# A change to a kernel

A Trainium2 kernel in Tile for eight cores. Each change is traced through the code before it is run; then its result is given, and at the end why.

## The inputs

From the reference program:

~~~python
D_MODEL = 1024
BATCH = 1
SEQ = 1024
DEPTH = 2
GRID_W = 64
CTX_LEN = 256
N_EVEN = (DEPTH + 1) // 2
N_ODD = DEPTH // 2
EPS = 1e-6
NA_HEADS = 8
NA_DH = 64
NA_W = NA_HEADS * NA_DH
NA_WIN_R = 8
NA_WIN_C = 16
DN_HEADS = 4
DN_DK = 128
DN_DV = 128
DN_QK_W = DN_HEADS * DN_DK
DN_W = DN_HEADS * DN_DV
DN_CONV_W = 2 * DN_QK_W + DN_W
DN_CONV = 5
DN_CHUNK = 64
MIX0_W = NA_W + DN_W
OFF_DN = 3 * NA_W
OFF_AB = OFF_DN + DN_CONV_W
OFF_Z = OFF_AB + 4 * DN_HEADS
IN0_W = OFF_Z + MIX0_W
HY_W = D_MODEL
HY_ORDER = 2
HY_DIRS = 2
HY_CONV = 3
HY_EMB = 33
HY_BANDS = (HY_EMB - 1) // 2
HY_FFN = 64
HY_TARGET = 1e-2
HY_DECAY_MIN = math.log(HY_TARGET) / 1.5
HY_DECAY_MAX = math.log(HY_TARGET) / 0.3
IN1_W = (HY_ORDER + 1) * HY_W + HY_W
kernel_name = 'hybrid_na_gdn_hyena_prefix_dit'
~~~

The reference program's inputs, by name, type and shape, before any split over the cores:

~~~text
x: bfloat16 [1, 1024, 1024]
c: bfloat16 [1, 1024]
ctx: bfloat16 [1, 256, 1024]
c_ctx: bfloat16 [1024]
e_norm_g: bfloat16 [1, 1024]
e_mod_w: bfloat16 [1, 1024, 3072]
e_mod_b: bfloat16 [1, 3072]
e_w_in: bfloat16 [1, 1024, 4112]
e_na_rpb: bfloat16 [1, 8, 15, 31]
e_dn_conv: bfloat16 [1, 5, 1536]
e_dn_a_log: bfloat16 [1, 2, 4]
e_dn_dt_bias: bfloat16 [1, 2, 4]
e_dn_norm_g: bfloat16 [1, 128]
e_w_out: bfloat16 [1, 1024, 1024]
o_norm_g: bfloat16 [1, 1024]
o_mod_w: bfloat16 [1, 1024, 3072]
o_mod_b: bfloat16 [1, 3072]
o_w_in: bfloat16 [1, 1024, 4096]
o_hy_conv: bfloat16 [1, 3, 3072]
o_ffn_w1: bfloat16 [1, 33, 64]
o_ffn_b1: bfloat16 [1, 64]
o_ffn_f1: bfloat16 [1, 64]
o_ffn_w2: bfloat16 [1, 64, 64]
o_ffn_b2: bfloat16 [1, 64]
o_ffn_f2: bfloat16 [1, 64]
o_ffn_w3: bfloat16 [1, 64, 4096]
o_hy_skip: bfloat16 [1, 2, 1024]
o_w_out: bfloat16 [1, 1024, 1024]
final_norm_g: bfloat16 [1024]
~~~

## The kernel

This version passes the check below. Parts that the changes do not touch are left out, as marked.

~~~python
import math
import numpy as np
from ml_dtypes import bfloat16
import concourse.bass as bass
from concourse import mybir
F32 = mybir.dt.float32
BF = mybir.dt.bfloat16
AF = mybir.ActivationFunctionType
OP = mybir.AluOpType
# ... lines 10 to 16 stand in the diff
def input_shard_spec():
    return {
        "e_mod_w": (None, None, ALL8),
        "e_mod_b": (None, ALL8),
        "o_mod_w": (None, None, ALL8),
        "o_mod_b": (None, ALL8),
        "e_na_rpb": (None, ALL8, None, None),
    }
def _constants():
# ... lines 26 to 41 left out
    for eo in (0, 1):
        for fn in (np.cos, np.sin):
            for kt in range(4):
                kk = kt * 128 + p
# ... lines 46 to 57 left out
    lm = []
    for lev in range(7):
# ... lines 60 to 62 left out
    c0 = np.clip(c - 8, 0, 48)
# ... lines 64 to 72 left out
    sel = np.zeros((8, 128, 2))
# ... lines 74 to 82 left out
    dec = np.abs(np.linspace(math.log(1e-2) / 1.5, math.log(1e-2) / 0.3, 1024))
    win = np.exp(-t * dec[None, :])
    o = np.zeros((8, 128, 8, 128))
    for core in range(8):
        for eo in (0, 1):
# ... lines 88 to 91 left out
def kernel(tc, ins, outs):
    nc = tc.nc
    ver, act, gps, pe, sp = nc.vector, nc.scalar, nc.gpsimd, nc.tensor, nc.sync
    C = {n: nc.inline_tensor(v, name="cst_" + n) for n, v in _constants().items()}
    cnt = [0]
    def nm(s):
        cnt[0] += 1
        return f"{s}{cnt[0]}"
    def dump(name, ap, dtype=BF):
        if not DEBUG:
            return
        t = nc.dram_tensor("dbg_" + name, list(ap.shape), dtype)
        DBG.append(name)
        nc.sync.dma_start(out=t[:], in_=ap)
    spid = nc.sync.partition_id()
    sh = nc.sync.snap(spid // 2)
    sd = nc.sync.snap(spid % 2)
# ... lines 109 to 112 left out
    with es:
        P0 = es.enter_context(tc.sbuf_pool(name="P0", bufs=1))
        psp = es.enter_context(tc.psum_pool(name="psp", bufs=6))
        pss = es.enter_context(tc.psum_pool(name="pss", bufs=1))
        def PS(cols=512, dt=F32, parts=128):
            return psp.tile([parts, cols], dt, name=nm("ps"), tag="ps")
        def T(pool, shape, dt=BF, name="t", **kw):
            return pool.tile(shape, dt, name=nm(name), **kw)
        def bcm(ap2, n):
            return ap2.unsqueeze(1).broadcast_to([ap2.shape[0], n, ap2.shape[1]])
        def bcl(ap2, n):
            return ap2.unsqueeze(2).broadcast_to([ap2.shape[0], ap2.shape[1], n])
        ck = T(P0, [128, 1856], name="ck")
        dirc = T(P0, [128, 512], name="dirc")
        sel = T(P0, [128, 2], name="sel")
        rows = T(P0, [62, 128], name="rows")
        cols = T(P0, [128, 62], F32, name="cols")
        ones = T(P0, [128, 128], name="ones")
        epst = T(P0, [128, 1], F32, name="epst")
        lnq = T(P0, [128, 1], F32, name="lnq")
        nhalf = T(P0, [128, 16], F32, name="nhalf")
        qsc = T(P0, [128, 1], F32, name="qsc")
        scal = T(P0, [128, 2], name="scal")
        ngd = T(P0, [128, 128], name="ngd")
        fing = T(P0, [128, 1024], name="fing")
        xown = T(P0, [128, 1024], name="xown")
        zs = T(P0, [128, 1024], name="zs")
        snd = T(P0, [128, 8, 192], name="snd")
        rcv = T(P0, [128, 8, 192], name="rcv")
        allm_e = T(P0, [128, 8, 6], F32, name="allme")
# ... lines 143 to 151 stand in the diff
        early = ExitStack()
# ... lines 153 to 222 stand in the diff
        cvec = T(P0, [128, 8, 2], name="cvec")
        act.activation(cvec[:].rearrange("p k o -> p o k"), cols[:, 0:16].rearrange("p (o k) -> p o k", o=2), AF.Silu)
        mm = T(P0, [128, 3, 2], F32, name="mm")
        pm = PS(8)
        for j in range(3):
            for k in range(8):
                pe.matmul(pm[:, 2 * j:2 * j + 2], modw[:, k, j * 128:(j + 1) * 128], cvec[:, k, :], start=k == 0, stop=k == 7)
        ver.tensor_tensor(mm[:], pm[:, 0:6].rearrange("p (j o) -> p j o", o=2), bcl(cols[:, 32:35], 2), OP.add)
        with tc.collective(replica_groups=G8, shared_outs=[allm_e[:]], sems=1) as cc:
            (r,) = cc.sems
# ... lines 233 to 270 stand in the diff
        pads = [T(PE_, [128, PADW], name="pad") for _ in range(3)]
        for t in pads:
            gps.memset(t[:, 0:2], 0.0)
            gps.memset(t[:, 258:262], 0.0)
            gps.memset(t[:, 1286:1288], 0.0)
# ... lines 276 to 284 stand in the diff
        def proj(mi, piece):
            o0, w0 = MT[mi]
            c0, n, w, o = piece
            ps = PS(512)
# ... lines 289 to 295 stand in the diff
                c0, n, w, o = piece
# ... lines 297 to 303 stand in the diff
                ps = PS(512)
                b0 = 0 if c0 == 0 else c0 + 4
# ... lines 306 to 312 stand in the diff
                if mi == 0:
# ... lines 314 to 325 stand in the diff
            pe.transpose(pt[:, k * 128:(k + 1) * 128], xn[:, k * 128:(k + 1) * 128], ident)
        for k in range(8):
            ver.tensor_scalar(hown[:, k, :], pt[:, k * 128:(k + 1) * 128], sce[:, k, 0:1], ame[:, k, 0:1], OP.mult, OP.add)
        for n in range(2):
            ps = PS(512)
            for k in range(8):
                pe.matmul(ps[:], hown[:, k, :], wz[:, k, n * 512:(n + 1) * 512], start=k == 0, stop=k == 7)
# ... lines 333 to 358 stand in the diff
                pe.transpose(pt[:, (n - lo) * 128:(n - lo + 1) * 128], src[:, n * 128:(n + 1) * 128], ident)
            v = pt[:, 0:(hi - lo) * 128].rearrange("p (n f) -> p n f", f=128)
            if sl is not None:
                v = v[:, :, sl[0]:sl[1]]
            return v
        for lo, hi in ((0, 5), (5, 10)):
# ... lines 365 to 417 stand in the diff
            ps = PS(512)
            w = (j1 - j0) * 64
            pe.matmul(ps[:, 0:w], flip, rpq[:, j0:j1, :].rearrange("p j c -> p (j c)"), start=True, stop=True)
            for par in range(2):
                hs = slice(par * 64, par * 64 + 64)
                ver.tensor_tensor(TB[hs, j0 + par:j1 + par, :], ps[hs, 0:w].rearrange("p (j c) -> p j c", c=64), bcm(vmask[hs, :], j1 - j0), OP.mult)
        gps.tensor_tensor(TB[:], TB[:], bcm(nmask, 16), OP.add)
        gps.tensor_tensor(TBm[:], TB[:, 3:12, :].rearrange("p j c -> p (j c)"), rmask, OP.add)
        dump("TB", TB[:])
        pg = PS(32)
        for q, lh in enumerate((U, SU, ones[:])):
            pe.matmul(pg[:, 10 * q:10 * q + 10], lh, gb[:], start=True, stop=True)
        eg3 = T(PD, [128, 3, 10], F32, name="eg3")
        act.activation(eg3[:].rearrange("p a b -> p (a b)"), pg[:, 0:30], AF.Exp)
        beg = T(PD, [128, 10], F32, name="beg")
        ver.tensor_tensor(beg[:], beta[:], eg3[:, 0, :], OP.mult)
        gSU = T(PD, [128, 10, 128], name="gSU")
# ... lines 435 to 447 stand in the diff
        for lo, hi in groups:
            w = (hi - lo) * 128
            ps = PS(512)
            pe.matmul(ps[:, 0:w], U, gSU[:, lo:hi, :], start=True, stop=False)
            pe.matmul(ps[:, 0:w], ident, bcm(SM, hi - lo), start=False, stop=True)
            act.activation(E[:, lo:hi, :].rearrange("p n j -> p (n j)"), ps[:, 0:w], AF.Exp)
            ps = PS(512)
            for n in range(lo, hi):
                pe.matmul(ps[:, (n - lo) * 128:(n - lo + 1) * 128], kTn[:, n * 128:(n + 1) * 128], kTn[:, n * 128:(n + 1) * 128], start=True, stop=True)
# ... lines 457 to 459 left out
        qe = T(PD, [128, 8, 128], name="qe")
        for lo, hi in ((0, 4), (4, 8)):
            ps = PS(512)
            for n in range(lo, hi):
                s = slice((n - lo) * 128, (n - lo + 1) * 128)
                pe.matmul(ps[:, s], gSU[:, n + 2, :], U, start=True, stop=False)
                pe.matmul(ps[:, s], ident, IM, start=False, stop=True)
            et = PR.tile([128, 512], BF, name=nm("et"), tag="et")
            act.activation(et[:], ps[:], AF.Exp)
            ps = PS(512)
            for n in range(lo, hi):
                pe.matmul(ps[:, (n - lo) * 128:(n - lo + 1) * 128], kTn[:, (n + 2) * 128:(n + 3) * 128], qTn[:, n * 128:(n + 1) * 128], start=True, stop=True)
            ver.tensor_tensor(Aq[:, lo:hi, :].rearrange("p n j -> p (n j)"), ps[:], et[:], OP.mult)
            ps = PS(512)
            for n in range(lo, hi):
# ... lines 475 to 481 stand in the diff
        Xm = T(PD, [128, 10, 128], name="Xm")
        def flat(t, lo, hi):
# ... lines 484 to 514 stand in the diff
        uw = T(PD, [128, 10, 256], name="uw")
        AT = T(PD, [128, 10, 128], name="AT")
        Mt = T(PD, [128, 8, 128], name="Mt")
        for n0 in range(0, 10, 2):
            ps = PS(512)
            for n in (n0, n0 + 1):
                pe.matmul(ps[:, (n - n0) * 256:(n - n0 + 1) * 256], Rm[:, n, :], VK[:, n, :], start=True, stop=True)
            act.copy(uw[:, n0:n0 + 2, :].rearrange("p n j -> p (n j)"), ps[:])
        for lo, hi in groups:
# ... lines 524 to 530 left out
        for lo, hi in ((0, 4), (4, 8)):
# ... lines 532 to 540 left out
        for m in range(9):
            c1 = 1 - m if m < 2 else 11 - m
            off = nc.tensor.snap(td * ((c1 - m) * 128) + m * 128)
# ... lines 544 to 550 left out
        for lo, hi in ((0, 4), (4, 8)):
            ps = PS(512)
            for n in range(lo, hi):
                s = slice((n - lo) * 128, (n - lo + 1) * 128)
                off = nc.tensor.snap(td * ((7 - 2 * n) * 128) + (2 + n) * 128)
# ... lines 556 to 559 left out
        for i in range(8):
# ... lines 561 to 563 left out
            S = pss.tile([128, 1024], F32, name=nm("S"), tag="S")
# ... lines 565 to 591 left out
            if inter:
                act.copy(PT[0:64, 768:896], pt[0:64, 768:896])
            po = PS(64)
            for b in range(4):
                pe.matmul(po[:, 0:64], PT[:, b * 128:(b + 1) * 128], Vn[:, 2 + kt0 + b, :], start=b == 0, stop=False)
            for b in range(2):
                pe.matmul(po[:, 0:64], PT[:, (4 + b) * 128:(5 + b) * 128], Vn[:, b, :], start=False, stop=(b == 1 and not inter))
            if inter:
# ... lines 600 to 647 stand in the diff
            gps.tensor_tensor(hh[:, b].rearrange("p q c -> p (q c)"), hh[:, b].rearrange("p q c -> p (q c)"), hrb[:], OP.mult)
        hv = hh[:].rearrange("p b (o d) c -> p b o d c", o=2)
        ha = T(PD, [128, 8, 256], name="ha")
        hb = T(PD, [128, 8, 256], name="hb")
        for o in range(2):
            gps.tensor_tensor(ha[:, :, o * 128:(o + 1) * 128], hv[:, :, o, 0, :], hv[:, :, o, 1, :], OP.add)
            gps.tensor_tensor(hb[:, :, o * 128:(o + 1) * 128], hv[:, :, o, 1, :], hv[:, :, o, 0, :], OP.subtract)
        ver.tensor_tensor(ha[0:1, 0, :], ha[0:1, 0, :], hsk[:].rearrange("p q c -> p (q c)"), OP.add)
        dump("ha", ha[:]); dump("hb", hb[:])
        gv = gspec[:]
        for ty in range(2):
# ... lines 659 to 663 left out
            src = ha if ty == 0 else hb
            for kp in range(2):
# ... lines 666 to 673 left out
                ob = PR.tile([128, 512], F32, name=nm("ob"), tag="ob")
                act.copy(ob[:], pst[1][:])
                e_ = pst[0][:].rearrange("p (k o c) -> p k o c", k=2, o=2)
                o_ = ob[:].rearrange("p (k o c) -> p k o c", k=2, o=2)
                for o in range(2):
                    ver.tensor_tensor(gv[:, o, ty, 2 * kp:2 * kp + 2, :], e_[:, :, o, :], o_[:, :, o, :], OP.add)
                    if ty == 0:
                        ver.tensor_tensor(gv[:, o, 2, 2 * kp:2 * kp + 2, :], e_[:, :, o, :], o_[:, :, o, :], OP.subtract)
                    else:
# ... lines 683 to 691 stand in the diff
                ps = PS(512)
# ... lines 693 to 705 stand in the diff
            cc.wait_inc(r, 16, acquire=[rcv[:]])
# ... lines 707 to 714 stand in the diff
        ver.tensor_tensor(dn[:], rv[:, :, 0, 64:192], rv[:, :, 1, 64:192], OP.add)
        mix = T(PH, [128, 1024], name="mix")
        ver.tensor_tensor(mix[:, 0:512].rearrange("p (r f) -> p r f", r=8), rcv[:, :, 0:64], zs[:, 0:512].rearrange("p (r f) -> p r f", r=8), OP.mult)
        ssd = T(PH, [128, 4], F32, name="ssd")
        rsd = T(PH, [128, 4], F32, name="rsd")
        for h in range(4):
            junk = PQ.tile([128, 128], BF, name=nm("jk"), tag="jk")
            act.activation(junk[:], dn[:, h, :], AF.Square, accum_out=ssd[:, h:h + 1])
# ... lines 723 to 733 left out
        for n in range(2):
# ... lines 735 to 739 left out
            junk = PQ.tile([128, 512], BF, name=nm("jk2"), tag="jk2")
# ... lines 741 to 754 left out
        with tc.collective(replica_groups=G8, shared_outs=[hall[:]], sems=1) as cc:
            (r,) = cc.sems
            cc.remote_dma_broadcast_einops(hall[:].rearrange("p r k t -> p r (k t)"), h2[:].rearrange("p k t -> p (k t)"), remote_sem=r, repeat="R p f -> S p R f")
            cc.wait_inc(r, 16, acquire=[hall[:]])
# ... lines 759 to 781 left out
        cur = ug[0]
        for o in range(2):
# ... lines 784 to 830 left out
            if o == 0:
                cur = z
# ... lines 833 to 835 left out
        with tc.collective(replica_groups=G8, shared_outs=[yr[:]], sems=1) as cc:
            (r,) = cc.sems
            cc.remote_dma_broadcast_einops(yr[:], yn[:], remote_sem=r, rearrange="R p S f -> S p R f")
            cc.wait_inc(r, 16, acquire=[yr[:]])
        x2 = T(PH, [128, 1024], F32, name="x2")
        for n in range(2):
# ... lines 842 to 846 left out
            junk = PQ.tile([128, 512], BF, name=nm("jk3"), tag="jk2")
# ... lines 848 to 851 left out
        ob = T(PH, [128, 1024], name="ob")
        ver.scalar_tensor_tensor(ob[:], x2[:], rs2[:], fing[:], OP.mult, OP.mult)
        fin = hall[:].rearrange("p r k t -> p r (k t)")
        with tc.collective(replica_groups=G8, shared_outs=[hall[:]], sems=1) as cc:
            (r,) = cc.sems
            cc.remote_dma_broadcast_einops(fin, ob[:], remote_sem=r, repeat="R p f -> S p R f")
            cc.wait_inc(r, 16, acquire=[hall[:]])
        sp.dma_start(out=outs[0][0].rearrange("(r p) n -> p r n", p=128), in_=fin)
~~~

## The check

Each version is built for the chip and then run in the instruction-level simulator with its race detector on. The run must end, and the outputs must be finite and agree with the reference within bounds. A version can fail by a data race, a semaphore race, a deadlock, NaN or inf, wrong values, a read of memory that it has not written, or a refusal by the build. The simulator fills memory that was never written with NaN and refuses most reads of bytes that still belong to an earlier tile. Tile gives a tile its slot at its first write; tiles of one tag take their slots in the order in which the code first writes them, while other ready work may be reordered; a deadlock over slots is found when the kernel is built. The race detector takes semaphore waits and drains, with what follows from them, as order. Queue order serves between TensorE's matmuls and transposes, except in the row-tile case below; on another engine it does not order a compute instruction's write after an earlier compute instruction's read, whatever the distance. It also counts as data races, when nothing orders them, two engines on one PSUM bank and 32-partition quadrant, reads included; two matmuls from different row tiles of one tiling mode into one bank and quadrant; and two Pool instructions in which different Q7 cores both read or both write the same 16 partitions, the cores being counted from each operand's start partition. A wait on an engine's compute instruction covers its earlier compute instructions. Most reads of SBUF or PSUM bytes last written under another tensor's name are refused, padding included.

## Change 1, to the kernel above

~~~diff
--- before.py
+++ after.py
@@ -10,7 +10,7 @@
 AX = mybir.AxisListType
 EPS = 1e-6
 NEG = -30000.0
-DEBUG = False
+DEBUG = True
 DBG = []
 ALL8 = ("core_a", "core_b", "hbm")
 G8 = [list(range(8))]
@@ -143,9 +143,9 @@
         allm_o = T(P0, [128, 8, 3], F32, name="allmo")
         wout = T(P0, [128, 8, 1024], name="wout")
         owin = T(P0, [128, 8, 512], name="owin")
-        owout = T(P0, [128, 8, 1024], name="owout")
         gspec = T(P0, [128, 2, 4, 4, 128], name="gspec")
         dghy = T(P0, [128, 9, 128], name="dghy")
+        hh = T(P0, [128, 8, 4, 128], name="hh")
         ident = ck[:, 0:128]
         U, SU, SM, IM = (dirc[:, q * 128:(q + 1) * 128] for q in range(4))
         PN = es.enter_context(tc.sbuf_pool(name="PN", bufs=1))
@@ -153,70 +153,99 @@
         PE_ = early.enter_context(tc.sbuf_pool(name="PE_", bufs=1))
         PW = early.enter_context(tc.sbuf_pool(name="PW", bufs=2))
         modw = T(PE_, [128, 8, 384], name="modw")
-        modw2 = T(PE_, [128, 8, 384], name="modw2")
         xT = T(PE_, [128, 8, 1280], name="xT")
         wlat = T(PE_, [128, 8, 592], name="wlat")
         wctx = T(PE_, [128, 8, 592], name="wctx")
         wz = T(PE_, [128, 8, 1024], name="wz")
         def pk(ap):
             return ap.rearrange("(k p) n -> p k n", p=128)
+        win = pk(ins["e_w_in"][0])
+        feats = T(PE_, [33, 1024], name="feats")
+        fw1 = T(PE_, [33, 64], name="fw1")
+        fw2 = T(PE_, [64, 64], name="fw2")
+        fw3 = T(PE_, [64, 4, 128], name="fw3")
+        fv = T(PE_, [64, 4], name="fv")
+        dec = T(PE_, [128, 8, 128], name="dec")
+        hsk = T(P0, [1, 2, 128], name="hsk")
+        xc = [T(PE_, [128, 1024], name="xc") for _ in range(2)]
+        xts = [xc[0][:], xc[1][:]] + [wz[:, k, :] for k in range(8)]
+        def ldx(n):
+            src = ins["ctx"][0, n * 128:(n + 1) * 128, :] if n < 2 else ins["x"][0, (n - 2) * 128:(n - 1) * 128, :]
+            sp.dma_start(out=xts[n], in_=src)
+        def ldw(o0, w0, src):
+            sp.dma_start(out=wlat[:, :, o0:o0 + w0], in_=win[:, :, src])
         sp.dma_start(out=rows[0:8, :], in_=ins["c"][:, :].rearrange("o (k p) -> (o k) p", p=128))
         sp.dma_start(out=rows[8:16, :], in_=ins["c_ctx"][:].rearrange("(k p) -> k p", p=128))
-        act.dma_start(out=ck[:], in_=C["ck"][:, :])
+        act.dma_start(out=ck[:, 0:128], in_=C["ck"][:, 0:128])
         act.dma_start(out=rows[16:24, :], in_=ins["e_norm_g"][:, :].rearrange("o (k p) -> (o k) p", p=128))
         act.dma_start(out=rows[24:32, :], in_=ins["o_norm_g"][:, :].rearrange("o (k p) -> (o k) p", p=128))
-        sp.dma_start(out=rows[32:35, :], in_=ins["e_mod_b"][:, :].rearrange("o (k p) -> (o k) p", p=128))
-        sp.dma_start(out=rows[35:38, :], in_=ins["o_mod_b"][:, :].rearrange("o (k p) -> (o k) p", p=128))
+        act.dma_start(out=rows[32:35, :], in_=ins["e_mod_b"][:, :].rearrange("o (k p) -> (o k) p", p=128))
+        act.dma_start(out=rows[35:38, :], in_=ins["o_mod_b"][:, :].rearrange("o (k p) -> (o k) p", p=128))
         for q in range(3):
             sp.dma_start(out=rows[38 + 5 * q:43 + 5 * q, :], in_=ins["e_dn_conv"][0][:, bass.ds(sh * 128 + q * 512, 128)])
         for q in range(3):
             sp.dma_start(out=rows[53 + 3 * q:56 + 3 * q, :], in_=ins["o_hy_conv"][0][:, bass.ds(spid * 128 + q * 1024, 128)])
-        act.dma_start(out=modw[:], in_=pk(ins["e_mod_w"][0]))
-        xt = []
-        order = [8, 9, 0, 1, 2, 3, 4, 5, 6, 7]
-        win = pk(ins["e_w_in"][0])
-        xts = {}
-        for n in range(10):
-            t = PW.tile([128, 1024], BF, name=nm("xt"), tag="xt")
-            src = ins["ctx"][0, n * 128:(n + 1) * 128, :] if n < 2 else ins["x"][0, (n - 2) * 128:(n - 1) * 128, :]
-            (act if n % 2 else sp).dma_start(out=t[:], in_=src)
-            xts[n] = t
-            if n == 1:
-                for q, (o0, w0) in enumerate(((0, 64), (1024, 64), (512, 64))):
-                    sp.dma_start(out=wlat[:, :, q * 64:(q + 1) * 64], in_=win[:, :, bass.ds(spid * 64 + o0, 64)])
-                sp.dma_start(out=wlat[:, :, 192:208], in_=win[:, :, 3072:3088])
-                for q in range(3):
-                    sp.dma_start(out=wlat[:, :, 208 + 128 * q:336 + 128 * q], in_=win[:, :, bass.ds(sh * 128 + 1536 + 512 * q, 128)])
-            if n == 0:
-                ver.memset(ones[:], 1.0)
-                ver.memset(epst[:], EPS)
-                ver.memset(lnq[:], math.log(128 ** -0.5))
-                gps.memset(nhalf[:], -0.5)
-                gps.memset(qsc[0:64, :], 0.125)
-                gps.memset(qsc[64:128, :], 1.0)
-                ssx = T(PE_, [128, 12], F32, name="ssx")
-                rsx = T(PE_, [128, 12], F32, name="rsx")
+        sp.dma_start(out=modw[:], in_=pk(ins["e_mod_w"][0]))
+        for n in range(6):
+            ldx(n)
+        ldw(336, 128, bass.ds(sh * 128 + 2048, 128))
+        ldw(208, 128, bass.ds(sh * 128 + 1536, 128))
+        for n in range(6, 10):
+            ldx(n)
+        ldw(464, 128, bass.ds(sh * 128 + 2560, 128))
+        ldw(128, 64, bass.ds(spid * 64 + 512, 64))
+        ldw(192, 16, slice(3072, 3088))
+        ldw(0, 64, bass.ds(spid * 64, 64))
+        ldw(64, 64, bass.ds(spid * 64 + 1024, 64))
+        sp.dma_start(out=sel[:], in_=C["sel"][bass.ds(spid, 1), :, :].rearrange("o p f -> (o p) f"))
+        sp.dma_start(out=scal[:, 0:1], in_=ins["e_dn_a_log"].rearrange("o d h -> (o d h)")[bass.ds(sd * 4 + sh, 1)].partition_broadcast(128))
+        sp.dma_start(out=scal[:, 1:2], in_=ins["e_dn_dt_bias"].rearrange("o d h -> (o d h)")[bass.ds(sd * 4 + sh, 1)].partition_broadcast(128))
+        sp.dma_start(out=dirc[:], in_=C["dirc"][bass.ds(sd, 1), :, :].rearrange("o p f -> (o p) f"))
+        sp.dma_start(out=feats[:], in_=C["feats"][:, :])
+        sp.dma_start(out=fw1[:], in_=ins["o_ffn_w1"][0])
+        sp.dma_start(out=fw2[:], in_=ins["o_ffn_w2"][0])
+        for q in range(4):
+            sp.dma_start(out=fw3[:, q, :], in_=ins["o_ffn_w3"][0][:, bass.ds(spid * 128 + q * 1024, 128)])
+        for q, n in enumerate(("o_ffn_b1", "o_ffn_f1", "o_ffn_b2", "o_ffn_f2")):
+            sp.dma_start(out=fv[:, q:q + 1], in_=ins[n][0].unsqueeze(1))
+        sp.dma_start(out=dec[:], in_=C["decay"][bass.ds(spid, 1), :, :].rearrange("o p (k f) -> (o p) k f", k=8))
+        sp.dma_start(out=ck[:, 128:1856], in_=C["ck"][:, 128:1856])
+        for q in range(2):
+            sp.dma_start(out=hsk[:, q, :], in_=ins["o_hy_skip"][0][q:q + 1, bass.ds(spid * 128, 128)])
+        rp = T(PN, [15, 127], name="rp")
+        gps.memset(rp[:], 0.0)
+        sp.dma_start(out=rp[:, 48:79], in_=ins["e_na_rpb"][0, 0, :, :])
+        rpd = nc.dram_tensor("rpd", [16, 127], BF)
+        sp.dma_start(out=rpd[0:15, :], in_=rp[:])
+        rpq = T(PN, [64, 15, 64], name="rpq")
+        sp.dma_start(out=xown[:], in_=ins["x"][0][bass.ds(spid * 128, 128), :])
+        sp.dma_start(out=rpq[:], in_=bass.AP(rpd[:, :].tensor, 0, [[1, 64], [127, 15], [1, 64]]))
+        sp.dma_start(out=ngd[:], in_=ins["e_dn_norm_g"][0].partition_broadcast(128))
+        ver.memset(ones[:], 1.0)
+        ver.memset(epst[:], EPS)
+        ver.memset(lnq[:], math.log(128 ** -0.5))
+        gps.memset(nhalf[:], -0.5)
+        gps.memset(qsc[0:64, :], 0.125)
+        gps.memset(qsc[64:128, :], 1.0)
+        ssx = T(PE_, [128, 12], F32, name="ssx")
+        rsx = T(PE_, [128, 12], F32, name="rsx")
         def rms_rs(ss_ap, rs_ap, width, n):
             gps.tensor_scalar(rs_ap, ss_ap, 1.0 / width, EPS, OP.mult, OP.add)
             gps.tensor_tensor(rs_ap, rs_ap, nhalf[:, 0:n], OP.pow)
-        for n in range(10):
+        def xprep(n):
             t = xts[n]
-            junk = PW.tile([128, 1024], BF, name=nm("junk"), tag="junk")
-            act.activation(junk[:], t[:], AF.Square, accum_out=ssx[:, n:n + 1])
+            xn = PW.tile([128, 1024], BF, name=nm("xn"), tag="xn")
+            junk = xn
+            if n % 2 == 0:
+                act.activation(junk[:], t, AF.Square, accum_out=ssx[:, n:n + 1])
+            else:
+                ver.scalar_tensor_tensor(junk[:], t, 1.0, t, OP.mult, OP.mult, accum_out=ssx[:, n:n + 1])
             rms_rs(ssx[:, n:n + 1], rsx[:, n:n + 1], 1024, 1)
-            xn = PW.tile([128, 1024], BF, name=nm("xn"), tag="xn")
-            ver.tensor_scalar(xn[:], t[:], rsx[:, n:n + 1], None, OP.mult)
+            ver.tensor_scalar(xn[:], t, rsx[:, n:n + 1], None, OP.mult)
             pt = PS(1024, BF)
             for k in range(8):
                 pe.transpose(pt[:, k * 128:(k + 1) * 128], xn[:, k * 128:(k + 1) * 128], ident)
             (ver.tensor_copy if n % 2 else act.copy)(xT[:, :, n * 128:(n + 1) * 128], pt[:].rearrange("p (k t) -> p k t", k=8))
-        act.dma_start(out=dirc[:], in_=C["dirc"][bass.ds(nc.scalar.snap(nc.scalar.partition_id() % 2), 1), :, :].rearrange("o p f -> (o p) f"))
-        sp.dma_start(out=sel[:], in_=C["sel"][bass.ds(spid, 1), :, :].rearrange("o p f -> (o p) f"))
-        sp.dma_start(out=scal[:, 0:1], in_=ins["e_dn_a_log"].rearrange("o d h -> (o d h)")[bass.ds(sd * 4 + sh, 1)].partition_broadcast(128))
-        sp.dma_start(out=scal[:, 1:2], in_=ins["e_dn_dt_bias"].rearrange("o d h -> (o d h)")[bass.ds(sd * 4 + sh, 1)].partition_broadcast(128))
-        sp.dma_start(out=xown[:], in_=ins["x"][0][bass.ds(spid * 128, 128), :])
-        act.dma_start(out=ngd[:], in_=ins["e_dn_norm_g"][0].partition_broadcast(128))
-        act.dma_start(out=fing[:], in_=ins["final_norm_g"][:].partition_broadcast(128))
         ptr = PS(128, BF)
         pe.transpose(ptr[:, 0:62], rows[:], ident[0:62, 0:62])
         ver.tensor_copy(cols[:], ptr[:, 0:62])
@@ -233,38 +262,26 @@
             cc.remote_dma_broadcast_einops(allm_e[:], mm[:].rearrange("p j o -> p (j o)"), remote_sem=r, repeat="R p f -> S p R f")
             cc.wait_inc(r, 16, acquire=[allm_e[:]])
         ame = allm_e[:].rearrange("p r (j o) -> p (r j) o", o=2)
+        for n in range(10):
+            xprep(n)
         sce = T(P0, [128, 8, 2], F32, name="sce")
         she = T(P0, [128, 8, 2], name="she")
         ver.tensor_scalar(sce[:], ame[:, 8:16, :], 1.0, None, OP.add)
         ver.tensor_tensor(sce[:], sce[:], bcl(cols[:, 16:24], 2), OP.mult)
         ver.tensor_copy(she[:], ame[:, 0:8, :])
         MT = [(0, 128), (128, 80), (208, 128), (336, 128), (464, 128)]
-        pb = PS(16)
-        for mi, (o0, w0) in enumerate(MT):
-            for k in range(8):
-                pe.matmul(pb[0:w0, 2 * mi:2 * mi + 2], wlat[:, k, o0:o0 + w0], she[:, k, :], start=k == 0, stop=k == 7)
         biasw = T(P0, [128, 5, 2], F32, name="biasw")
-        for mi, (o0, w0) in enumerate(MT):
-            ver.tensor_copy(biasw[0:w0, mi, :], pb[0:w0, 2 * mi:2 * mi + 2])
-        for k in range(8):
-            gps.tensor_scalar(wctx[:, k, :], wlat[:, k, :], sce[:, k, 1:2], None, OP.mult)
-        for k in range(8):
-            ver.tensor_scalar(wlat[:, k, :], wlat[:, k, :], sce[:, k, 0:1], None, OP.mult)
-        sp.dma_start(out=modw2[:], in_=pk(ins["o_mod_w"][0]))
-        mm2 = T(P0, [128, 3], F32, name="mm2")
-        pm = PS(8)
-        for j in range(3):
-            for k in range(8):
-                pe.matmul(pm[:, 2 * j:2 * j + 1], modw2[:, k, j * 128:(j + 1) * 128], cvec[:, k, 0:1], start=k == 0, stop=k == 7)
-        ver.tensor_tensor(mm2[:], pm[:, 0:6].rearrange("p (j o) -> p j o", o=2)[:, :, 0], cols[:, 35:38], OP.add)
-        with tc.collective(replica_groups=G8, shared_outs=[allm_o[:]], sems=1) as cc:
-            (r,) = cc.sems
-            cc.remote_dma_broadcast_einops(allm_o[:], mm2[:], remote_sem=r, repeat="R p f -> S p R f")
-            cc.wait_inc(r, 16, acquire=[allm_o[:]])
-        amo = allm_o[:].rearrange("p r j -> p (r j)")
-        sco = T(P0, [128, 8], F32, name="sco")
-        ver.scalar_tensor_tensor(sco[:], amo[:, 8:16], 1.0, cols[:, 24:32], OP.add, OP.mult)
-        act.dma_start(out=wz[:], in_=pk(ins["e_w_in"][0])[:, :, 3088:4112])
+        def wprep(mi):
+            o0, w0 = MT[mi]
+            pb = PS(2)
+            for k in range(8):
+                pe.matmul(pb[0:w0, :], wlat[:, k, o0:o0 + w0], she[:, k, :], start=k == 0, stop=k == 7)
+            ver.tensor_copy(biasw[0:w0, mi, :], pb[0:w0, :])
+            if mi != 2:
+                for k in range(8):
+                    ver.tensor_scalar(wctx[:, k, o0:o0 + w0], wlat[:, k, o0:o0 + w0], sce[:, k, 1:2], None, OP.mult)
+            for k in range(8):
+                ver.tensor_scalar(wlat[:, k, o0:o0 + w0], wlat[:, k, o0:o0 + w0], sce[:, k, 0:1], None, OP.mult)
         qv = T(PN, [128, 1280], name="qv")
         kab = T(PN, [80, 1280], name="kab")
         PADW = 1288
@@ -276,9 +293,7 @@
         pieces = [(0, 256, wctx, 1), (256, 512, wlat, 0), (768, 512, wlat, 0)]
         dgdn = T(PE_, [128, 15, 128], name="dgdn")
         for j in range(15):
-            gps.tensor_scalar(dgdn[:, j, :], ident, cols[:, 38 + j:39 + j], None, OP.mult)
-        for j in range(9):
-            gps.tensor_scalar(dghy[:, j, :], ident, cols[:, 53 + j:54 + j], None, OP.mult)
+            ver.tensor_scalar(dgdn[:, j, :], ident, cols[:, 38 + j:39 + j], None, OP.mult)
         sT = [T(PE_, [128, 1280], name="sT") for _ in range(3)]
         kTn = T(PN, [128, 1280], name="kTn")
         qTn = T(PN, [128, 1024], name="qTn")
@@ -289,7 +304,8 @@
             for k in range(8):
                 pe.matmul(ps[0:w0, 0:n], w[:, k, o0:o0 + w0], xT[:, k, c0:c0 + n], start=k == 0, stop=k == 7)
             return ps
-        for mi in (3, 2, 4):
+        def dnproj(mi):
+            wprep(mi)
             for piece in pieces:
                 if mi == 2 and piece[3] == 1:
                     continue
@@ -297,7 +313,7 @@
                 ps = proj(mi, piece)
                 d0 = 2 if c0 == 0 else c0 + 6
                 ver.tensor_scalar(pads[mi - 2][:, d0:d0 + n], ps[:, 0:n], biasw[:, mi, o:o + 1], None, OP.add)
-        for mi in (3, 2, 4):
+        def dnconv(mi):
             for c0, n, w, o in pieces:
                 if mi == 2 and o == 1:
                     continue
@@ -306,7 +322,8 @@
                 for j in range(5):
                     pe.matmul(ps[:, 0:n], dgdn[:, (mi - 2) * 5 + j, :], pads[mi - 2][:, b0 + j:b0 + j + n], start=j == 0, stop=j == 4)
                 act.activation(sT[mi - 2][:, c0:c0 + n], ps[:, 0:n], AF.Silu)
-        for mi in (1, 0):
+        def naproj(mi):
+            wprep(mi)
             for piece in pieces:
                 c0, n, w, o = piece
                 ps = proj(mi, piece)
@@ -314,12 +331,66 @@
                     ver.tensor_scalar(qv[:, c0:c0 + n], ps[:, 0:n], biasw[:, 0, o:o + 1], qsc[:, 0:1], OP.add, OP.mult)
                 else:
                     ver.tensor_scalar(kab[:, c0:c0 + n], ps[0:80, 0:n], biasw[0:80, 1, o:o + 1], None, OP.add)
+        dnproj(3)
+        dnproj(2)
+        dnconv(3)
+        dnproj(4)
+        dnconv(2)
+        naproj(1)
+        dnconv(4)
         dump("qv", qv[:]); dump("kab", kab[:]); dump("skT", sT[1][:]); dump("sqT", sT[0][:, 256:]); dump("svT", sT[2][:])
+        sp.dma_start(out=modw[:], in_=pk(ins["o_mod_w"][0]))
+        mm2 = T(P0, [128, 3], F32, name="mm2")
+        pm = PS(8)
+        for j in range(3):
+            for k in range(8):
+                pe.matmul(pm[:, 2 * j:2 * j + 1], modw[:, k, j * 128:(j + 1) * 128], cvec[:, k, 0:1], start=k == 0, stop=k == 7)
+        ver.tensor_tensor(mm2[:], pm[:, 0:6].rearrange("p (j o) -> p j o", o=2)[:, :, 0], cols[:, 35:38], OP.add)
+        with tc.collective(replica_groups=G8, shared_outs=[allm_o[:]], sems=1) as cc:
+            (r,) = cc.sems
+            cc.remote_dma_broadcast_einops(allm_o[:], mm2[:], remote_sem=r, repeat="R p f -> S p R f")
+            cc.wait_inc(r, 16, acquire=[allm_o[:]])
+        amo = allm_o[:].rearrange("p r j -> p (r j)")
+        sco = T(P0, [128, 8], F32, name="sco")
+        ver.scalar_tensor_tensor(sco[:], amo[:, 8:16], 1.0, cols[:, 24:32], OP.add, OP.mult)
+        sp.dma_start(out=wz[:], in_=pk(ins["e_w_in"][0])[:, :, 3088:4112])
+        sp.dma_start(out=wout[:], in_=pk(ins["e_w_out"][0]))
+        fsc = T(PE_, [64, 4], F32, name="fsc")
+        for q in range(2):
+            ver.tensor_scalar(fsc[:, 2 * q:2 * q + 1], fv[:, 2 * q + 1:2 * q + 2], 1.0 / (2 * math.pi), None, OP.mult)
+            ver.tensor_tensor(fsc[:, 2 * q + 1:2 * q + 2], fsc[:, 2 * q:2 * q + 1], fv[:, 2 * q:2 * q + 1], OP.mult)
+        MAG = 12582912.0
+        cur = feats
+        wcur = fw1
+        for q in range(2):
+            nxt = T(PE_, [64, 1024], name="hid")
+            for hf in range(2):
+                ps = PS(512)
+                pe.matmul(ps[0:64, :], wcur[:], cur[:, hf * 512:(hf + 1) * 512], start=True, stop=True)
+                a1 = PW.tile([128, 512], F32, name=nm("a1"), tag="fa")
+                a2 = PW.tile([128, 512], F32, name=nm("a2"), tag="fa")
+                ver.tensor_scalar(a1[0:64, :], ps[0:64, :], fsc[:, 2 * q:2 * q + 1], fsc[:, 2 * q + 1:2 * q + 2], OP.mult, OP.add)
+                ver.tensor_scalar(a2[0:64, :], a1[0:64, :], MAG, MAG, OP.add, OP.subtract)
+                ver.tensor_tensor(a1[0:64, :], a1[0:64, :], a2[0:64, :], OP.subtract)
+                act.activation(nxt[:, hf * 512:(hf + 1) * 512], a1[0:64, :], AF.Sin, scale=6.283185)
+            cur, wcur = nxt, fw2
+        dump("hid", cur[:])
+        pss_ = PS(512)
+        for eo in range(2):
+            for tt in range(4):
+                b = eo * 4 + tt
+                ps = PS(512)
+                pe.matmul(ps[:], cur[:, tt * 256 + eo:(tt + 1) * 256:2], fw3[:].rearrange("p q c -> p (q c)"), start=True, stop=True)
+                ver.tensor_tensor(hh[:, b], ps[:].rearrange("p (q c) -> p q c", q=4), bcm(dec[:, b, :], 4), OP.mult)
+                sq = PW.tile([128, 512], BF, name=nm("hsq"), tag="sq")
+                gps.tensor_tensor(sq[:], hh[:, b].rearrange("p q c -> p (q c)"), hh[:, b].rearrange("p q c -> p (q c)"), OP.mult)
+                pe.matmul(pss_[:], ones[:], sq[:], start=b == 0, stop=b == 7)
+        hss = T(P0, [128, 512], F32, name="hss")
+        ver.tensor_copy(hss[:], pss_[:])
         hown = T(PE_, [128, 8, 128], name="hown")
-        junk = PW.tile([128, 1024], BF, name=nm("junk"), tag="junk")
-        act.activation(junk[:], xown[:], AF.Square, accum_out=ssx[:, 10:11])
+        xn = PW.tile([128, 1024], BF, name=nm("xn"), tag="xn")
+        act.activation(xn[:], xown[:], AF.Square, accum_out=ssx[:, 10:11])
         rms_rs(ssx[:, 10:11], rsx[:, 10:11], 1024, 1)
-        xn = PW.tile([128, 1024], BF, name=nm("xn"), tag="xn")
         ver.tensor_scalar(xn[:], xown[:], rsx[:, 10:11], None, OP.mult)
         pt = PS(1024, BF)
         for k in range(8):
@@ -333,26 +404,53 @@
             act.activation(zs[:, n * 512:(n + 1) * 512], ps[:], AF.Silu)
         gps.tensor_tensor(zs[:, 512:].rearrange("p (h v) -> p h v", h=4), zs[:, 512:].rearrange("p (h v) -> p h v", h=4), bcm(ngd[:], 4), OP.mult)
         dump("zs", zs[:])
-        def l2n(src, dst, c0, n, off, bias):
+        lnt = T(PE_, [128, 2304], F32, name="lnt")
+        def l2a(src, c0, n, off):
             sq = PW.tile([128, 512], BF, name=nm("sq"), tag="sq")
             ver.tensor_tensor(sq[:, 0:n], src[:, c0:c0 + n], src[:, c0:c0 + n], OP.mult)
             ps = PS(512)
             pe.matmul(ps[:, 0:n], ones[:], sq[:, 0:n], start=True, stop=True)
-            ln = PW.tile([128, 512], F32, name=nm("ln"), tag="ln")
-            act.activation(ln[:, 0:n], ps[:, 0:n], AF.Ln, bias=epst[:])
+            act.activation(lnt[:, off + c0:off + c0 + n], ps[:, 0:n], AF.Ln, bias=epst[:])
+        def l2b(src, dst, c0, n, off, doff, bias):
             rn = PW.tile([128, 512], BF, name=nm("rn"), tag="rn")
             if bias is None:
-                act.activation(rn[:, 0:n], ln[:, 0:n], AF.Exp, scale=-0.5)
+                act.activation(rn[:, 0:n], lnt[:, off + c0:off + c0 + n], AF.Exp, scale=-0.5)
             else:
-                act.activation(rn[:, 0:n], ln[:, 0:n], AF.Exp, scale=-0.5, bias=bias)
-            ver.tensor_tensor(dst[:, c0 - off:c0 - off + n], src[:, c0:c0 + n], rn[:, 0:n], OP.mult)
+                act.activation(rn[:, 0:n], lnt[:, off + c0:off + c0 + n], AF.Exp, scale=-0.5, bias=bias)
+            ver.tensor_tensor(dst[:, c0 - doff:c0 - doff + n], src[:, c0:c0 + n], rn[:, 0:n], OP.mult)
+        pab = PS(32)
+        for n in range(10):
+            pe.matmul(pab[:, 2 * n:2 * n + 2], kab[:, n * 128:(n + 1) * 128], sel[0:80, :], start=True, stop=True)
+        ab = T(PN, [128, 2, 10], F32, name="ab")
+        pabv = pab[:, 0:20].rearrange("p (n o) -> p o n", o=2)
+        ver.tensor_scalar(ab[:, 0, :], pabv[:, 0, :], scal[:, 1:2], None, OP.add)
+        ver.tensor_scalar(ab[:, 1, :], pabv[:, 1, :], -1.0, None, OP.mult)
+        t1 = T(PN, [128, 2, 10], F32, name="t1")
+        ver.scalar_tensor_tensor(t1[:], ab[:], -1.0, ab[:], OP.mult, OP.max)
+        act.activation(t1[:], t1[:], AF.Exp, scale=-1.0)
+        ea = T(PN, [128, 1], F32, name="ea")
+        act.activation(ea[:], scal[:, 0:1], AF.Exp)
+        act.activation(t1[:], t1[:], AF.Ln, bias=1.0)
         for c0, n, w, o in pieces:
-            l2n(sT[1], kTn, c0, n, 0, None)
+            l2a(sT[1], c0, n, 0)
         for c0, n, w, o in pieces[1:]:
-            l2n(sT[0], qTn, c0, n, 256, lnq[:])
+            l2a(sT[0], c0, n, 1024)
+        spt = T(PN, [128, 2, 10], F32, name="spt")
+        ver.scalar_tensor_tensor(spt[:], ab[:], 0.0, t1[:], OP.max, OP.add)
+        for c0, n, w, o in pieces:
+            l2b(sT[1], kTn, c0, n, 0, 0, None)
+        beta = T(PN, [128, 10], F32, name="beta")
+        act.activation(beta[:], spt[:, 1, :], AF.Exp, scale=-1.0)
+        gf = T(PN, [128, 10], F32, name="gf")
+        ver.tensor_scalar(gf[:], spt[:, 0, :], ea[:, 0:1], -1.0, OP.mult, OP.mult)
+        gb = T(PN, [128, 10], name="gb")
+        ver.tensor_copy(gb[:], gf[:])
+        for c0, n, w, o in pieces[1:]:
+            l2b(sT[0], qTn, c0, n, 1024, 256, lnq[:])
         Kt = T(PN, [128, 10, 128], name="Kt")
         Vt = T(PN, [128, 10, 128], name="Vt")
         Vn = T(PN, [128, 10, 64], name="Vn")
+        naproj(0)
         def tgroup(src, dst, lo, hi, sl=None):
             pt = PS(1024, BF)
             for n in range(lo, hi):
@@ -365,53 +463,20 @@
             act.copy(Vt[:, lo:hi, :], tgroup(sT[2], Vt, lo, hi))
             ver.tensor_copy(Kt[:, lo:hi, :], tgroup(kTn, Kt, lo, hi))
             act.copy(Vn[:, lo:hi, :], tgroup(qv, Vn, lo, hi, (64, 128)))
-        pab = PS(32)
-        for n in range(10):
-            pe.matmul(pab[:, 2 * n:2 * n + 2], kab[:, n * 128:(n + 1) * 128], sel[0:80, :], start=True, stop=True)
-        ab = T(PN, [128, 2, 10], F32, name="ab")
-        pabv = pab[:, 0:20].rearrange("p (n o) -> p o n", o=2)
-        ver.tensor_scalar(ab[:, 0, :], pabv[:, 0, :], scal[:, 1:2], None, OP.add)
-        ver.tensor_scalar(ab[:, 1, :], pabv[:, 1, :], -1.0, None, OP.mult)
-        t1 = T(PN, [128, 2, 10], F32, name="t1")
-        act.activation(t1[:], ab[:], AF.Abs)
-        act.activation(t1[:], t1[:], AF.Exp, scale=-1.0)
-        act.activation(t1[:], t1[:], AF.Ln, bias=1.0)
-        spt = T(PN, [128, 2, 10], F32, name="spt")
-        ver.scalar_tensor_tensor(spt[:], ab[:], 0.0, t1[:], OP.max, OP.add)
-        beta = T(PN, [128, 10], F32, name="beta")
-        act.activation(beta[:], spt[:, 1, :], AF.Exp, scale=-1.0)
-        ea = T(PN, [128, 1], F32, name="ea")
-        act.activation(ea[:], scal[:, 0:1], AF.Exp)
-        gf = T(PN, [128, 10], F32, name="gf")
-        ver.tensor_scalar(gf[:], spt[:, 0, :], ea[:, 0:1], -1.0, OP.mult, OP.mult)
-        gb = T(PN, [128, 10], name="gb")
-        ver.tensor_copy(gb[:], gf[:])
         dump("gf", gf[:], F32); dump("beta", beta[:], F32); dump("kTn", kTn[:]); dump("qTn", qTn[:]); dump("Vt", Vt[:]); dump("Kt", Kt[:])
         early.close()
         PM = es.enter_context(tc.sbuf_pool(name="PM", bufs=1))
         dft_f = T(PM, [128, 16, 512], name="dftf")
-        sp.dma_start(out=wout[:], in_=pk(ins["e_w_out"][0]))
-        feats = T(PM, [33, 1024], name="feats")
-        fw1 = T(PM, [33, 64], name="fw1")
-        fw2 = T(PM, [64, 64], name="fw2")
-        fw3 = T(PM, [64, 4, 128], name="fw3")
-        fv = T(PM, [64, 4], name="fv")
-        dec = T(PM, [128, 8, 128], name="dec")
-        hsk = T(PM, [1, 2, 128], name="hsk")
-        hh = T(PM, [128, 8, 4, 128], name="hh")
+        dft_i = T(PM, [128, 16, 512], name="dfti")
+        owout = T(PM, [128, 8, 1024], name="owout")
+        for q in range(4):
+            sp.dma_start(out=owin[:, :, q * 128:(q + 1) * 128], in_=pk(ins["o_w_in"][0])[:, :, bass.ds(spid * 128 + q * 1024, 128)])
         late = ExitStack()
         PD = late.enter_context(tc.sbuf_pool(name="PD", bufs=1))
         PR = late.enter_context(tc.sbuf_pool(name="PR", bufs=2))
-        rp = T(PM, [15, 127], name="rp")
-        gps.memset(rp[:], 0.0)
-        sp.dma_start(out=rp[:, 48:79], in_=ins["e_na_rpb"][0, 0, :, :])
-        rpd = nc.dram_tensor("rpd", [16, 127], BF)
-        sp.dma_start(out=rpd[0:15, :], in_=rp[:])
         TB = T(PN, [128, 16, 64], name="TB")
         TBm = T(PN, [128, 576], name="TBm")
         gps.memset(TB[:], 0.0)
-        rpq = T(PN, [64, 15, 64], name="rpq")
-        sp.dma_start(out=rpq[:], in_=bass.AP(rpd[:, :].tensor, 0, [[1, 64], [127, 15], [1, 64]]))
         vmask, nmask, rmask = ck[:, 1024:1088], ck[:, 1088:1152], ck[:, 1152:1728]
         flip = ck[0:64, 1728:1856]
         for j0, j1 in ((0, 8), (8, 15)):
@@ -435,13 +500,14 @@
         gB = T(PD, [128, 8, 128], name="gB")
         for n in range(10):
             ver.tensor_scalar(gSU[:, n, :], SU, gf[:, n:n + 1], None, OP.mult)
-        gps.tensor_copy(gB[:], bcl(gf[:, 2:10], 128))
+        for n in range(8):
+            ver.tensor_scalar(gB[:, n, :], ones[:], gf[:, n + 2:n + 3], None, OP.mult)
         VK = T(PD, [128, 10, 256], name="VK")
         Kd = T(PD, [128, 10, 128], name="Kd")
         for n in range(10):
-            gps.tensor_scalar(VK[:, n, 0:128], Vt[:, n, :], beta[:, n:n + 1], None, OP.mult)
-            gps.tensor_scalar(VK[:, n, 128:256], Kt[:, n, :], beg[:, n:n + 1], None, OP.mult)
-            gps.tensor_scalar(Kd[:, n, :], Kt[:, n, :], eg3[:, 1, n:n + 1], None, OP.mult)
+            ver.tensor_scalar(VK[:, n, 0:128], Vt[:, n, :], beta[:, n:n + 1], None, OP.mult)
+            ver.tensor_scalar(VK[:, n, 128:256], Kt[:, n, :], beg[:, n:n + 1], None, OP.mult)
+            ver.tensor_scalar(Kd[:, n, :], Kt[:, n, :], eg3[:, 1, n:n + 1], None, OP.mult)
         groups = [(0, 4), (4, 8), (8, 10)]
         E = T(PD, [128, 10, 128], name="E")
         L = T(PD, [128, 10, 128], name="L")
@@ -475,7 +541,7 @@
                 pe.matmul(ps[:, (n - lo) * 128:(n - lo + 1) * 128], gB[:, n, :], U, start=True, stop=True)
             et = PR.tile([128, 512], BF, name=nm("et"), tag="et")
             act.activation(et[:], ps[:], AF.Exp)
-            gps.tensor_tensor(qe[:, lo:hi, :].rearrange("p n j -> p (n j)"), qTn[:, lo * 128:hi * 128], et[:], OP.mult)
+            ver.tensor_tensor(qe[:, lo:hi, :].rearrange("p n j -> p (n j)"), qTn[:, lo * 128:hi * 128], et[:], OP.mult)
         dump("L", L[:]); dump("Aq", Aq[:]); dump("qe", qe[:])
         Tm = T(PD, [128, 10, 128], name="Tm")
         Rm = T(PD, [128, 10, 128], name="Rm")
@@ -484,31 +550,27 @@
             return t[:, lo:hi, :].rearrange("p n j -> p (n j)")
         for lev in range(7):
             lm = ck[:, 128 + lev * 128:256 + lev * 128]
-            Lo = PR.tile([128, 10, 128], BF, name=nm("Lo"), tag="Lo")
-            for lo, hi in groups:
-                gps.tensor_tensor(Lo[:, lo:hi, :], L[:, lo:hi, :], bcm(lm, hi - lo), OP.mult)
             for lo, hi in groups:
                 w = (hi - lo) * 128
                 ps = PS(512)
                 for n in range(lo, hi):
                     s = slice((n - lo) * 128, (n - lo + 1) * 128)
-                    pe.matmul(ps[:, s], Lo[:, n, :], ident if lev == 0 else Rm[:, n, :], start=True, stop=True)
-                if lev == 0:
-                    ver.tensor_tensor(Rm[:, lo:hi, :], ps[:, 0:w].rearrange("p (n j) -> p n j", j=128), bcm(ident, hi - lo), OP.add)
-                    gps.tensor_tensor(Tm[:, lo:hi, :], Lo[:, lo:hi, :], bcm(ident, hi - lo), OP.add)
-                    continue
-                act.copy(flat(Xm, lo, hi), ps[:, 0:w])
+                    pe.matmul(ps[:, s], L[:, n, :], ident if lev == 0 else Rm[:, n, :], start=True, stop=True)
+                ver.tensor_tensor(Xm[:, lo:hi, :], ps[:, 0:w].rearrange("p (n j) -> p n j", j=128), bcm(lm, hi - lo), OP.mult)
                 if lev < 6:
                     p2 = PS(512)
                     for n in range(lo, hi):
                         s = slice((n - lo) * 128, (n - lo + 1) * 128)
-                        pe.matmul(p2[:, s], Xm[:, n, :], Tm[:, n, :], start=True, stop=False)
-                        pe.matmul(p2[:, s], ident, Tm[:, n, :], start=False, stop=True)
-                p1 = PS(512)
-                for n in range(lo, hi):
-                    s = slice((n - lo) * 128, (n - lo + 1) * 128)
-                    pe.matmul(p1[:, s], Tm[:, n, :], Xm[:, n, :], start=True, stop=True)
-                ver.tensor_tensor(flat(Rm, lo, hi), p1[:, 0:w], flat(Rm, lo, hi), OP.add)
+                        pe.matmul(p2[:, s], Xm[:, n, :], ident if lev == 0 else Tm[:, n, :], start=True, stop=False)
+                        pe.matmul(p2[:, s], ident, ident if lev == 0 else Tm[:, n, :], start=False, stop=True)
+                if lev == 0:
+                    ver.tensor_tensor(Rm[:, lo:hi, :], Xm[:, lo:hi, :], bcm(ident, hi - lo), OP.add)
+                else:
+                    p1 = PS(512)
+                    for n in range(lo, hi):
+                        s = slice((n - lo) * 128, (n - lo + 1) * 128)
+                        pe.matmul(p1[:, s], Tm[:, n, :], Xm[:, n, :], start=True, stop=True)
+                    ver.tensor_tensor(flat(Rm, lo, hi), p1[:, 0:w], flat(Rm, lo, hi), OP.add)
                 if lev < 6:
                     act.copy(flat(Tm, lo, hi), p2[:, 0:w])
         dump("Rm", Rm[:])
@@ -600,48 +662,8 @@
                 pe.matmul(po[:, 0:64], PT[0:64, 768:896], Vn[0:64, 2 + kt0 + 4, :], start=False, stop=True)
             act.activation(snd[:, i, 0:64], po[:, 0:64], AF.Copy, scale=rsm[:])
         dump("snd", snd[:])
-        sp.dma_start(out=feats[:], in_=C["feats"][:, :])
-        sp.dma_start(out=fw1[:], in_=ins["o_ffn_w1"][0])
-        sp.dma_start(out=fw2[:], in_=ins["o_ffn_w2"][0])
-        for q in range(4):
-            sp.dma_start(out=fw3[:, q, :], in_=ins["o_ffn_w3"][0][:, bass.ds(spid * 128 + q * 1024, 128)])
-        for q, n in enumerate(("o_ffn_b1", "o_ffn_f1", "o_ffn_b2", "o_ffn_f2")):
-            sp.dma_start(out=fv[:, q:q + 1], in_=ins[n][0].unsqueeze(1))
-        sp.dma_start(out=dec[:], in_=C["decay"][bass.ds(spid, 1), :, :].rearrange("o p (k f) -> (o p) k f", k=8))
-        for q in range(2):
-            sp.dma_start(out=hsk[:, q, :], in_=ins["o_hy_skip"][0][q:q + 1, bass.ds(spid * 128, 128)])
-        fsc = T(PM, [64, 4], F32, name="fsc")
-        for q in range(2):
-            ver.tensor_scalar(fsc[:, 2 * q:2 * q + 1], fv[:, 2 * q + 1:2 * q + 2], 1.0 / (2 * math.pi), None, OP.mult)
-            ver.tensor_tensor(fsc[:, 2 * q + 1:2 * q + 2], fsc[:, 2 * q:2 * q + 1], fv[:, 2 * q:2 * q + 1], OP.mult)
-        MAG = 12582912.0
-        cur = feats
-        wcur = fw1
-        for q in range(2):
-            nxt = T(PD, [64, 1024], name="hid")
-            for hf in range(2):
-                ps = PS(512)
-                pe.matmul(ps[0:64, :], wcur[:], cur[:, hf * 512:(hf + 1) * 512], start=True, stop=True)
-                a1 = PR.tile([128, 512], F32, name=nm("a1"), tag="ob")
-                a2 = PR.tile([128, 512], F32, name=nm("a2"), tag="ob")
-                ver.tensor_scalar(a1[0:64, :], ps[0:64, :], fsc[:, 2 * q:2 * q + 1], fsc[:, 2 * q + 1:2 * q + 2], OP.mult, OP.add)
-                ver.tensor_scalar(a2[0:64, :], a1[0:64, :], MAG, MAG, OP.add, OP.subtract)
-                ver.tensor_tensor(a1[0:64, :], a1[0:64, :], a2[0:64, :], OP.subtract)
-                act.activation(nxt[:, hf * 512:(hf + 1) * 512], a1[0:64, :], AF.Sin, scale=6.283185)
-            cur, wcur = nxt, fw2
-        dump("hid", cur[:])
-        pss_ = PS(512)
-        for eo in range(2):
-            for tt in range(4):
-                b = eo * 4 + tt
-                ps = PS(512)
-                pe.matmul(ps[:], cur[:, tt * 256 + eo:(tt + 1) * 256:2], fw3[:].rearrange("p q c -> p (q c)"), start=True, stop=True)
-                ver.tensor_tensor(hh[:, b], ps[:].rearrange("p (q c) -> p q c", q=4), bcm(dec[:, b, :], 4), OP.mult)
-                sq = PR.tile([128, 512], BF, name=nm("hsq"), tag="et")
-                gps.tensor_tensor(sq[:], hh[:, b].rearrange("p q c -> p (q c)"), hh[:, b].rearrange("p q c -> p (q c)"), OP.mult)
-                pe.matmul(pss_[:], ones[:], sq[:], start=b == 0, stop=b == 7)
         hrs = T(PD, [128, 512], F32, name="hrs")
-        act.activation(hrs[:], pss_[:], AF.Ln, bias=epst[:])
+        act.activation(hrs[:], hss[:], AF.Ln, bias=epst[:])
         hrb = T(PD, [128, 512], name="hrb")
         act.activation(hrb[:], hrs[:], AF.Exp, scale=-0.5)
         for b in range(8):
@@ -683,9 +705,9 @@
                         ver.tensor_tensor(gv[:, o, 3, 2 * kp:2 * kp + 2, :], o_[:, :, o, :], e_[:, :, o, :], OP.subtract)
         dump("gspec", gspec[:])
         sp.dma_start(out=dft_f[:], in_=C["dft_f"][:, :].rearrange("p (b k) -> p b k", b=16))
-        for q in range(4):
-            sp.dma_start(out=owin[:, :, q * 128:(q + 1) * 128], in_=pk(ins["o_w_in"][0])[:, :, bass.ds(spid * 128 + q * 1024, 128)])
+        sp.dma_start(out=dft_i[:], in_=C["dft_i"][:, :].rearrange("p (b k) -> p b k", b=16))
         sp.dma_start(out=owout[:], in_=pk(ins["o_w_out"][0]))
+        sp.dma_start(out=fing[:], in_=ins["final_norm_g"][:].partition_broadcast(128))
         def fold_gate(gcols, w):
             gbt = PD.tile([128, 1024], BF, name=nm("gbt"), tag="gbt")
             for half in range(2):
@@ -693,13 +715,15 @@
                 for q in range(4):
                     kk = half * 4 + q
                     dg = PR.tile([128, 128], BF, name=nm("dg"), tag="dg")
-                    gps.tensor_scalar(dg[:], ident, gcols(kk), None, OP.mult)
+                    ver.tensor_scalar(dg[:], ident, gcols(kk), None, OP.mult)
                     pe.matmul(ps[:, q * 128:(q + 1) * 128], ones[:], dg[:], start=True, stop=True)
                 act.copy(gbt[:, half * 512:(half + 1) * 512], ps[:])
             for k in range(8):
                 gps.tensor_tensor(w[:, k, :], w[:, k, :], gbt[:], OP.mult)
         fold_gate(lambda kk: ame[:, 16 + kk, 0:1], wout)
         fold_gate(lambda kk: amo[:, 16 + kk:17 + kk], owout)
+        for j in range(9):
+            ver.tensor_scalar(dghy[:, j, :], ident, cols[:, 53 + j:54 + j], None, OP.mult)
         with tc.collective(replica_groups=G8, shared_outs=[rcv[:]], sems=1) as cc:
             (r,) = cc.sems
             cc.remote_dma_broadcast_einops(rcv[:], snd[:], remote_sem=r, rearrange="R p S f -> S p R f")
@@ -707,8 +731,6 @@
         late.close()
         PH = es.enter_context(tc.sbuf_pool(name="PH", bufs=1))
         PQ = es.enter_context(tc.sbuf_pool(name="PQ", bufs=1))
-        dft_i = T(PH, [128, 16, 512], name="dfti")
-        sp.dma_start(out=dft_i[:], in_=C["dft_i"][:, :].rearrange("p (b k) -> p b k", b=16))
         x1 = T(PH, [128, 1024], F32, name="x1")
         dn = T(PH, [128, 4, 128], name="dn")
         rv = rcv[:].rearrange("p (h d) f -> p h d f", d=2)
~~~

### Trace

1. The diff, in order:
   - `DEBUG = True`: every `dump` now makes a DRAM tensor and a DMA on `nc.sync`.
   - `owout` leaves P0, `hh` enters P0.
   - `modw2` goes. Filter weights (`feats`, `fw1`, `fw2`, `fw3`, `fv`, `dec`) move to PE_, `hsk` to P0. Eight of the ten x tiles are loaded into `wz[:, k, :]`. The loads are reordered, and the `rp`/`rpd`/`rpq` bounce moves forward.
   - `xprep` replaces the norm loop, with `junk = xn` (tag "xn").
   - Bias and weight scaling become `wprep(mi)`; the `dgdn` products move to Vector.
   - Projections become `dnproj`, `dnconv` and `naproj`, called in a new order; `naproj(0)` comes much later than `naproj(1)`.
   - The second modulation collective and the Hyena filter network move ahead of `early.close()`. `hss` is added.
   - `l2n` splits into `l2a`/`l2b` through `lnt`; the gates move up.
   - `dft_i` and `owout` move to PM.
   - The seven-level inverse masks the product `Xm` in place of `Lo`.
   - Several Pool products move to Vector; `dghy` is made late.

2. `wz` as staging. `ldx(n)` for n = 2..9 writes `wz[:, 0..7, :]`, 1024 bf16 each, which is one full row slice of `[128, 8, 1024]`. `xprep(n)` reads the same slices, and `sp.dma_start(out=wz[:], ...)` overwrites them later in program order. Tile records the write-after-read under the one name, so it makes the DMA wait. Closed.

3. `junk = xn`. For n even, ScalarE writes `junk`, then Vector writes `xn` from `t` and `rsx`. This is write-after-write on one tile, and `rsx` also depends on the first instruction through `ssx`. For n odd both are Vector, with Pool's `rms_rs` between them. Closed.

4. `wprep(mi)`. Does the bias see unscaled weights? The matmuls into `pb` read `wlat[:, k, o0:o0+w0]`, the `wctx` scale reads it, and only then does `wlat` scale in place. For mi = 3 the columns are 336..463, loaded by `ldw(336, 128, ...)`. For mi = 2, `wctx` columns 208..335 stay unwritten, but `dnproj(2)` skips the piece with `piece[3] == 1`. For mi = 1, columns 128..207 come from the 64-wide and the 16-wide load. All are written first. Closed.

5. The `ck` load in two parts: columns 0..127 first, 128..1855 later. Together they make 1856 columns; `ident` is in the first part. Closed.

6. `rpd` bounce. The pattern's last element is 63 + 14·127 + 63 = 1904, and rows 0..14 hold 15·127 = 1905 elements, indices 0..1904. Row 15 is not touched. Closed.

7. The inverse. Old: `Lo` masked, then Loᵀ·R. New: Lᵀ·R, then masked by `lm` at the output's indices. With R block diagonal at level lev, the product's block (i, j) comes only from L's block (j, i), so the two agree when `lm` is symmetric and constant on each such block. The lines that fill `lm` (60 to 62) are left out. The constant serves both directions while `dirc` is picked by `sd`, which is consistent with symmetry but does not prove it. At lev 0, `Rm = Xm + ident`, and `Tm` is `Xm`ᵀ plus identity by matmul, as before. No fault shown.

8. PSUM tag "ps", 6 slots. `pss_` is held over seven more `PS(512)` tiles, each freed after its one Vector read, so only one slot is tied up. `pss_` is read by `ver.tensor_copy(hss[:], pss_[:])`. In the level loop `ps`, `p2` and `p1` are live together, three at most per group. Closed. The accumulation group in `pss_` owns its bank, so other matmuls' `first_mm` cannot clear its bits; the Trainium skill's PSUM page states that such clearing is confined to the written bank and quadrants.

9. Legality of moved operands. `ver.scalar_tensor_tensor(t1[:], ab[:], -1.0, ab[:], OP.mult, OP.max)` gives max(-a, a), the absolute value, from SBUF inputs in one quadrant. The Pool instructions in the filter part touch `hh` and `sq`, both SBUF. Closed.

10. Space. Early phase, roughly, with the printed tiles: P0 about 63 KiB, PN about 22 KiB, PE_ about 104 KiB (`xT` 20, `wz` 16, `wlat` and `wctx` 18.5, `lnt` 9), PW about 12 KiB. That is near 201 KiB against about 208. It is an estimate, not a refusal. The later phase has tiles in lines left out, so its total cannot be formed.

11. The dumps, now live. Each call is `t = nc.dram_tensor("dbg_" + name, ...)` and `nc.sync.dma_start(out=t[:], in_=ap)`. The dtypes of the printed dumps match: `gf` and `beta` pass F32, the rest are bf16. So who writes each source before its dump?
    - After `dnconv(4)`: `dump("qv", qv[:]); dump("kab", kab[:]); dump("skT", ...)`.
    - `kab`: written by `naproj(1)` over 0..255, 256..767 and 768..1279. All 1280 columns, 80 rows. Written.
    - `sT[1]` and `sT[2]`: written by `dnconv(3)` and `dnconv(4)` over all three pieces. `sT[0][:, 256:]`: `dnconv(2)` skips only the context piece, so 256..1279 are written.
    - `qv`: written where `if mi == 0:` leads to `ver.tensor_scalar(qv[:, c0:c0 + n], ...)`, that is, only in `naproj(0)`. The calls before the dump are `dnproj(3)`, `dnproj(2)`, `dnconv(3)`, `dnproj(4)`, `dnconv(2)`, `naproj(1)`, `dnconv(4)`. None has mi = 0 with `naproj`.

12. Does any other line write `qv` first? Its allocation is `qv = T(PN, [128, 1280], name="qv")` with no memset. `naproj(0)` stands after `Vn = T(PN, ...)`, well below the dump. In the old code the loop `for mi in (1, 0)` ended before the dump, and `DEBUG = False` made the dump return at once; the diff removes both protections. The DMA cannot be ordered after `naproj(0)`: dependencies follow program order, and the read comes first in it. So all 128 × 1280 elements of `qv` are read with no earlier write under that name, and with no slot assigned yet.

13. The other dumps. `zs`, `hid`, `TB`, `L`, `Rm`, `snd`, `ha`, `hb`, `gspec` and the `gf`/`kTn` group all follow their printed writers, or writers in lines left out. No second fault is shown there.

14. Forecast. The read of `qv` happens on every schedule and on every core, and precedes any numeric comparison. Whether the builder stops at a slotless tile or the simulator refuses the bytes, the cause is a read of memory never written. The space estimate and the `lm` symmetry are only possible concerns and rank below it.

Verdict before the run: it reads memory that it has not written, or goes out of bounds (chance of passing: 4 in 100).

### Result

The version read memory that it had not written, or went out of bounds.

~~~text
concourse.bass_interp.WorkerFailure: Worker process crashed during simulation: 1 (exit code 1), 2 (exit code 1), 3 (exit code 1), 4 (exit code 1), 5 (exit code 1), 6 (exit code 1), 7 (exit code 1), 8 (exit code 1)
Worker 1 raised RuntimeError: Attempt to read data for sbuf tensor qv70_413 (id: 63) accessed memory that's uninitialized
(The other workers' errors are in this exception's `raised`, and on stderr.)
~~~

## Trying a fix

Step 11 already found this fault. The message's sbuf tensor `qv70_413` is the tile `qv`, read by `dump("qv", qv[:])` before `naproj(0)` writes it. Worker 1 reports it, and all 8 workers crash. The dump has to follow that call.

~~~diff
--- before.py
+++ after.py
@@ -339,5 +339,5 @@
         naproj(1)
         dnconv(4)
-        dump("qv", qv[:]); dump("kab", kab[:]); dump("skT", sT[1][:]); dump("sqT", sT[0][:, 256:]); dump("svT", sT[2][:])
+        dump("kab", kab[:]); dump("skT", sT[1][:]); dump("sqT", sT[0][:, 256:]); dump("svT", sT[2][:])
         sp.dma_start(out=modw[:], in_=pk(ins["o_mod_w"][0]))
         mm2 = T(P0, [128, 3], F32, name="mm2")
@@ -452,4 +452,5 @@
         Vn = T(PN, [128, 10, 64], name="Vn")
         naproj(0)
+        dump("qv", qv[:])
         def tgroup(src, dst, lo, hi, sl=None):
             pt = PS(1024, BF)
~~~

`naproj(0)` writes `qv` over columns 0..255, 256..767 and 768..1279 on 128 partitions, so the moved DMA reads only written elements. No tile is added, and the build has already accepted the space. The other printed dumps follow their writers. What remains is that the failed run stopped early: the masked product in the inverse needs a symmetric `lm`, and dumps of tiles written in left-out lines are untested. Both risks look small. Chance of passing: 84 in 100.

The patched version passed the check.

The run confirms that the moved dump closes the fault: `dump("qv", qv[:])` now follows `naproj(0)`, so it copies the finished `qv`. The patch cures the fault and gives up nothing of the change; `DEBUG = True` and every dump stay. The two hunks were tested together, and the patched version was not run on a chip. The pass also covers the forecast's two open points, the masked product and the dumps with left-out writers, within the simulator.

## Why change 1 failed

The rule, that most reads of never-written memory are refused, this DMA's included, comes from the check and the message. Before the change, the dump followed both trips of `for mi in (1, 0)`, and `DEBUG = False` made it return at once.

On a chip the DMA would copy stale bytes into `dbg_qv`, a debug tensor that no output line reads, so by the code only the debug copy would be wrong; not run.

The trace in hindsight. Step 12 decided it, on step 11's call list. Step 12's "no slot assigned yet" and step 14's doubt whether the builder stops at a slotless tile are settled: the kernel was built, and the simulator's workers raised the error.

Step 1 is false in that the second modulation collective moves ahead of `early.close()`: it already stood there, and moves from before the projections to after `dnconv(4)`; of the two only the filter network crosses that line. Step 7's "by matmul, as before" holds for the value only: at lev 0 the old code made `Tm` with a Pool add of `Lo` and `ident`. Step 8 is false in "`ps`, `p2` and `p1` are live together": the matmuls into `p2` and `p1` read `Xm`, whose write is the last read of `ps`, so one group holds two at most; groups may overlap.

The patched version passes, so slots, the early space estimate of step 10 and the symmetry of `lm` in step 7, which rested on left-out lines, gave no failure in the build or the simulator. Step 13 also leaned on left-out writers.

To carry over. When a change turns debug dumps on and moves computation, check for each dump that the writer of its source still stands above it in program order.
